# Encoder trunk with gated delta-rule mixing, memory attention, feed-forward and token gating

A Trainium2 kernel in raw Bass, and a series of changes to it. Each change is traced through the code, then its result is given.

Weights stream in 512-column blocks of eight slabs; act copies each slab into `w_hi`, dve writes the remainder into `w_lo`, and pe multiplies both into PSUM. Slabs are ordered by `hi_ready`, `slabs_split` and `slab_used`, and four auxiliary PSUM banks turn over through `aux_filled` and `aux_drained`. A loop of three groups computes a two-direction delta-rule mixer for four heads each, with pe on products, act on activations, dve on elementwise work and reductions, and pool on inverse roots, gate products and clearing. Memory attention, output projections, feed-forward halves and a gated mixing layer follow. All engines run their own programs, and counted semaphores, with per-group offsets inside that loop, order the shared buffers.

## The inputs

The reference program's inputs, by name, type and shape:

~~~text
x: float32 [1, 256, 2048]
mem: float32 [1, 256, 2048]
mem_norm_g: float32 [2048]
tok_norm_g: float32 [2, 2048]
dn_w_in: float32 [1, 2048, 6704]
dn_conv_w: float32 [1, 5, 4608]
dn_a_log: float32 [1, 2, 12]
dn_dt_bias: float32 [1, 2, 12]
dn_out_norm_g: float32 [1, 128]
gm_w_in: float32 [1, 2048, 3584]
gm_v_norm_g: float32 [1, 1536]
gm_w_s: float32 [1, 12, 128, 128]
gm_b_s: float32 [1, 12, 128]
mem_w_kv: float32 [2, 2048, 1024]
tok_w_out: float32 [2, 2048, 2048]
ffn_norm_g: float32 [2, 2048]
ffn_w1: float32 [2, 2048, 8192]
ffn_w2: float32 [2, 8192, 2048]
final_norm_g: float32 [2048]
~~~

## The kernel

This version passes the check below. Parts that the changes do not touch are left out, as marked.

~~~python
from contextlib import ExitStack
import numpy as np
import concourse.bass as bass
from concourse import mybir
F32 = mybir.dt.float32
F32R = mybir.dt.float32r
ACT = mybir.ActivationFunctionType
ALU = mybir.AluOpType
AX = mybir.AxisListType
P = 128
D = 2048
SEQ = 256
HD = 128
NH = 12
MIX = NH * HD
CONV = 5
CHUNK = 64
HID = 8192
NB = 512
KT = D // P
SLABS = 8
EPS = 1e-6
LEVELS = (2, 4, 8, 16, 32)
BIG = 1e30
C_ID, C_UP, C_LO, C_BLK, C_SEL, C_BIGF, C_BIGB, C_M1L, C_M1T, C_LEV, C_ONE = (
    0, 128, 256, 384, 512, 768, 896, 1024, 1152, 1280, 1600)
C_ALL = 1728
G_G, G_GC, G_EGC, G_EKD, G_BETA, G_CD = 0, 2, 4, 6, 8, 10
G_ROWS = 14
# ... lines 30 to 50 left out
R_KV, R_DN, R_QM, R_OUT = 0, 4, 16, (17, 52)
R_FFN = (21, 56)
R_GM = 45
R_END = 80
B_DN, B_QM, B_GM = 4, 16, 53
B_OUT = (17, 60)
B_FFN = (21, 64)
B_LAST = 95
A_SMALL, A_MEMN, A_KT, A_XN, A_GATE = 0, 2, 10, 14, 22
A_DN = 24
DN_AUX = 88
# ... lines 62 to 67 left out
A_WS = A_TN1 + 8
A_SG = A_WS + 3
# ... lines 70 to 73 left out
A_FFN = (A_FFN0, A_FFN1)
X_MEM, X_X, X_MIX0, X_FN0, X_TN1, X_MIX1, X_FN1 = range(7)
GN_MEM, GN_TOK, GN_FFN, GN_OUT, GN_BS = 0, 16, 48, 80, 81
N_SMALL = 93
def level_aux(l, direction, what):
    base = DI + 6 * l
    if l < len(LEVELS) - 1:
        return base + {("Y", 0): 0, ("Y", 1): 1, ("XY", 0): 2, ("YX", 0): 3, ("XY", 1): 4, ("YX", 1): 5}[what, direction]
    return base + {("Y", 0): 0, ("Y", 1): 1, ("YX", 0): 2, ("XY", 1): 3}[what, direction]
def step_aux(t, direction, what):
    base = DK + (0, 4, 10, 16)[t]
    if t == 0:
        return base + {("O", 0): 0, ("K", 0): 1, ("O", 1): 2, ("K", 1): 3}[what, direction]
    if t < 3:
        return base + {("W", 0): 0, ("W", 1): 1, ("O", 0): 2, ("K", 0): 3, ("O", 1): 4, ("K", 1): 5}[what, direction]
    return base + {("W", 0): 0, ("W", 1): 1, ("O", 0): 2, ("O", 1): 3}[what, direction]
def encoder_trunk(nc, x, mem, consts, mem_norm_g, tok_norm_g, dn_w_in, dn_conv_w, dn_a_log, dn_dt_bias,
# ... lines 91 to 94 left out
    def sem(name):
        if name not in sem_of:
            sem_of[name] = ctx.enter_context(nc.semaphore(name))
        return sem_of[name]
    def sb(stack, name, shape, dt=F32):
        return stack.enter_context(nc.sbuf_tensor(name, shape, dt))
    with ctx:
        cst = sb(ctx, "cst", [P, C_ALL])
        raw = sb(ctx, "raw", [P, 4, 2, NB])
        w_hi = sb(ctx, "w_hi", [P, 2, 2, NB], F32R)
        w_lo = sb(ctx, "w_lo", [P, 2, 2, NB], F32R)
        xT_hi = sb(ctx, "xT_hi", [P, KT, SEQ], F32R)
        xT_lo = sb(ctx, "xT_lo", [P, KT, SEQ], F32R)
        h = sb(ctx, "h", [P, 2, D])
        memKT = sb(ctx, "memKT", [P, 2, 4, SEQ])
        memV = sb(ctx, "memV", [P, 2, 2, NB])
        mix = sb(ctx, "mix", [P, 2, MIX])
        gains = sb(ctx, "gains", [P, N_SMALL])
        conv_w = sb(ctx, "conv_w", [P, 180])
        stat = sb(ctx, "stat", [P, 4])
        rstd = sb(ctx, "rstd", [P, 2])
        neg_half = sb(ctx, "neg_half", [P, 8])
        zeros = sb(ctx, "zeros", [P, CHUNK])
        banks = [ctx.enter_context(nc.psum_tensor(f"pair{i}", [P, NB], F32)) for i in range(4)]
        aux = [ctx.enter_context(nc.psum_tensor(f"aux{i}", [P, NB], F32)) for i in range(4)]
        dn = ExitStack()
        r1 = sb(dn, "r1", [P, 6192])
        tok = sb(dn, "tok", [P, 3, 2, NB])
        kqT = sb(dn, "kqT", [P, 2, 4, SEQ])
        Y = sb(dn, "Y", [P, 2, 8, P])
        attnT = sb(dn, "attnT", [P, 2, 2, 4, P])
        S = sb(dn, "S", [P, 2, 4, P])
        vn = sb(dn, "vn", [P, 2, 2, 4, P])
        o = sb(dn, "o", [P, 2, NB])
        gall = sb(dn, "gall", [P, 2 * G_ROWS, NH])
# ... lines 130 to 133 left out
        rows24 = sb(dn, "rows24", [P, 2, 24])
        ss = sb(dn, "ss", [P, 3, 2, 4])
        rs = sb(dn, "rs", [P, 3, 2, 4])
        before = ExitStack()
        wg_hi = sb(before, "wg_hi", [P, KT, 48], F32R)
# ... lines 139 to 148 left out
        NT = r1[:, 0:2048].rearrange("p (d m h i) -> p d m h i", d=2, m=2, h=4)
        XL = r1[:, 2048:4096].rearrange("p (d m h i) -> p d m h i", d=2, m=2, h=4)
        XT = r1[:, 4096:6144].rearrange("p (d m h i) -> p d m h i", d=2, m=2, h=4)
# ... lines 152 to 200 left out
        def filled(e, n, rounds=0):
            e.wait_ge(aux_filled[n % 4], rounds + (n // 4 + 1))
        def drained(e, n, rounds=0):
            e.wait_ge(aux_drained[n % 4], rounds + (n // 4 + 2))
        def may_fill(e, n, rounds=0):
            e.wait_ge(aux_drained[n % 4], rounds + (n // 4 + 1))
        def result(e, B):
            e.wait_ge(slab_used, B * 8 + 10)
        def residual(e, R):
            for m in range(2):
                e.wait_ge(result_drained[m], R + 2)
        def freed(ins, n):
            return ins.then_inc(aux_drained[n % 4], 1)
        def free_result(ins, m):
            return ins.then_inc(result_drained[m], 1)
        block = ctx.enter_context(nc.Block())
        @block.sync
        def _(sp):
# ... lines 219 to 235 left out
            def stream_ffn(layer):
                with sp.Fori(0, 2) as half:
# ... lines 238 to 240 left out
                    with sp.Fori(0, 4) as i:
                        for s in range(2 * SLABS):
                            B = half * 16 + i * 2 + (B_FFN[layer] + 8 + s // 8)
# ... lines 244 to 274 left out
            sp.dma_start(ws[:], gm_w_s[0].rearrange("g i j -> i g j")).then_inc(sem("ws_loaded"), 16)
            sp.dma_start(vgain[:], gm_v_norm_g[0:1].broadcast_to([P, MIX])).then_inc(sem("vgain_loaded"), 16)
            stream(gm_w_in[0], MIX, B_GM, 3)
            stream(gm_w_in[0], 0, B_GM + 3, 3)
# ... lines 279 to 282 left out
            sp.dma_start(final_gain, final_norm_g.rearrange("(a d) -> a d", a=1)
                         .broadcast_to([P, D])).then_inc(sem("final_gain_loaded"), 16)
            for m in range(2):
                sp.wait_ge(sem(f"output_ready{m}"), 1)
# ... lines 287 to 289 left out
        def _(pe):
# ... lines 291 to 318 left out
            def pair_transposes(n, src, p, rounds=0):
                transposes(n, [((k * 2 + m) * P, src[:, m, (2 * p + k) * P:(2 * p + k + 1) * P])
                               for k in range(2) for m in range(2)], rounds)
            def norm_transposes(fill, src, count):
                pe.wait_ge(sem("normalised"), count)
                for p in range(8):
                    pair_transposes(fill[p], src, p)
# ... lines 326 to 365 left out
            def deltanet(g):
# ... lines 367 to 371 left out
                def product(n, lhs, rhs, width, mats):
                    fill(n)
                    for i in range(mats):
                        mm = pe.matmul(bank(n)[:, i * width:(i + 1) * width], lhs(i), rhs(i), start=True, stop=True)
                    done(mm, n)
# ... lines 377 to 460 left out
                for m in range(2):
                    have(DD + 4 + m)
                for d in range(2):
                    for m in range(2):
                        product(DJ + 4 + 2 * d + m, lambda i: Wmat[d][:, m, i, :],
                                lambda i: tok[:, 2, m, i * P:(i + 1) * P], P, 4)
                yield
                for d in range(2):
                    pe.wait_ge(sem("qd_done"), g * 4 + 2 * (d + 1))
                    for hp in range(2):
                        transposes(A_DN + DJ + 8 + 2 * d + hp,
                                   [((2 * k + m) * P, qd[:, d, m, 2 * hp + k, :]) for k in range(2) for m in range(2)],
                                   rnd)
                yield
                for t in range(4):
                    place = [(t // 2, t % 2), ((3 - t) // 2, (3 - t) % 2)]
                    if t:
                        for d in range(2):
                            m, half = place[d]
                            have(step_aux(t - 1, d, "K"))
                            if t == 1 and d == 1:
                                have(DJ + 10)
                            product(step_aux(t, d, "W"), lambda i: negwT[:, d, i, m * P:(m + 1) * P],
                                    lambda i: S[:, d, i, :], P, 4)
                        yield
                    for d in range(2):
                        m, half = place[d]
                        n = step_aux(t, d, "O")
                        if t:
                            have(step_aux(t, d, "W"))
                        else:
                            pe.wait_ge(sem("v_new"), g * 20 + (d + 1))
                        fill(n)
                        for i in range(4):
                            if t:
                                pe.matmul(bank(n)[:, i * P:(i + 1) * P], qdT[d][:, i, m * P:(m + 1) * P], S[:, d, i, :],
                                          start=True, stop=False)
                            mm = pe.matmul(bank(n)[:, i * P:(i + 1) * P], attnT[:, d, m, i, :], vn[:, d, half, i, :],
                                           start=t == 0, stop=True)
                        done(mm, n)
# ... lines 501 to 512 left out
            def attention(layer, n0, R):
                for m in range(2):
                    pe.wait_ge(result_drained[m], R + 3)
                for hp in range(2):
                    pair_transposes(n0 + hp, q_mem, hp)
                for m in range(2):
                    for hp in range(2):
                        n = n0 + 2 + 2 * m + hp
                        drained(pe, n0 + hp)
                        may_fill(pe, n)
                        for k in range(2):
                            mm = pe.matmul(aux[n % 4][:, k * 256:(k + 1) * 256], q_memT[:, 2 * hp + k, m * P:(m + 1) * P],
                                           memKT[:, layer, 2 * hp + k, :], start=True, stop=True)
                        mm.then_inc(aux_filled[n % 4], 1)
                pe.wait_ge(sem("prob_ready"), 4 * layer + 4)
                for i in range(4):
                    transposes(n0 + 6 + i, [((mt * 2 + m) * P, prob[:, m, i, mt * P:(mt + 1) * P])
                                            for mt in range(2) for m in range(2)])
                for hp in range(2):
                    n = n0 + 10 + hp
                    drained(pe, n0 + 6 + 2 * hp)
                    drained(pe, n0 + 7 + 2 * hp)
                    may_fill(pe, n)
                    for k in range(2):
                        for mt in range(2):
                            mm = pe.matmul(aux[n % 4][:, k * 256:(k + 1) * 256],
                                           memV[:, layer, mt, (2 * hp + k) * P:(2 * hp + k + 1) * P],
                                           probT[:, mt, 2 * hp + k, :], start=mt == 0, stop=mt == 1)
                    mm.then_inc(aux_filled[n % 4], 1)
            def out_projection(layer):
                with pe.Fori(0, 2) as i:
                    for c in range(2):
                        R = R_OUT[layer] + c
                        proj_block(i * 2 + (B_OUT[layer] + c), i * 2 + R, R % 2, fill=mix_fill[layer])
            def hidden_transposes(layer, half, it, j):
                pe.wait_ge(sem("squared"), half * 8 + it * 2 + (16 * layer + j + 1))
                for q in range(2):
                    pair_transposes(A_FFN[layer] + 2 * j + q, relu[:, j], q, half * 4 + it)
# ... lines 551 to 561 left out
                    def down(i, c, between):
                        for s in range(16):
                            if s == 4 and between is not None:
                                between()
                            drained(pe, A_FFN[layer] + s, half * 4)
                            slab(half * 16 + i * 2 + (B_FFN[layer] + 8 + 2 * c + s // 8), s % 8,
                                 half * 12 + i + (R_FFN[layer] + 8 + c), (R_FFN[layer] + c) % 2, 2 * s,
                                 hid_hi, hid_lo, s == 15)
# ... lines 570 to 609 left out
        def _(act):
            def split(B, s):
                act.wait_ge(landed[s % 4], B * 32 + 16 * (s // 4 + 1))
                act.wait_ge(slab_used, B * 8 + (s + 1))
                act.activation(w_hi[:, s % 2], raw[:, s % 4], ACT.Copy).then_inc(hi_ready, 1)
            def head(B):
                for s in range(2):
                    split(B, s)
            def tail(B, between=None, at=5):
                for s in range(2, SLABS):
                    split(B, s)
                    if s == at and between is not None:
                        between()
            def copy_result(B, parity, m, dst, func=ACT.Copy):
                result(act, B)
                free_result(act.activation(dst, banks[2 * parity + m][:], func), m)
            def sum_squares(src, junk, m):
                act.activation(junk, src, ACT.Square, accum_out=stat[:, m:m + 1]).then_inc(sem(f"squares_summed{m}"), 1)
            def norm(r, xn):
                sum_squares(h[:, 0], xn[:, 0], 0)
                act.wait_ge(sem("rstd_ready"), 2 * r + 2)
                act.activation(xn[:, 0], h[:, 0], ACT.Copy, scale=rstd[:, 0:1]).then_inc(sem("normalised"), 1)
            def operand_hi(n, p, gain):
                filled(act, n)
                if gain is None:
                    act.activation(xT_hi[:, 2 * p:2 * p + 2, :], pair(n), ACT.Copy).then_inc(sem("xT_hi_ready"), 2)
                else:
                    for k in range(2):
                        c = gain + (2 * p + k) * (gain != GN_OUT)
                        act.activation(xT_hi[:, 2 * p + k, :], aux[n % 4][:, k * SEQ:(k + 1) * SEQ], ACT.Copy,
                                       scale=gains[:, c:c + 1]).then_inc(sem("xT_hi_ready"), 1)
            def copy_aux(n, dst, src):
                filled(act, n)
                freed(act.activation(dst, src, ACT.Copy), n)
# ... lines 644 to 683 left out
            def deltanet(g):
# ... lines 685 to 695 left out
                    act.activation(conv[:, 4 * X:4 * X + 4, :], conv[:, 4 * X:4 * X + 4, :], ACT.Silu
                                   ).then_inc(sem("silu_done"), 1)
                for m in range(2):
                    act.wait_ge(result_drained[m], g * 4 + (R_DN + 6))
                act.activation(proj[:, 3], proj[:, 3], ACT.Silu).then_inc(sem("silu_done"), 1)
                yield
                for n in range(4):
                    fil(DD + n)
                    if n >= 2:
                        act.wait_ge(sem("head_sums"), g * 6 + (n - 1))
                    act.activation(sq[:, n % 2], bank(DD + n)[:].rearrange("p (h i) -> p h i", h=4), ACT.Square
                                   ).then_inc(sem("head_squares"), 1)
                for m in range(2):
                    fil(DD + 4 + m)
                    free(act.activation(tok[:, 2, m], bank(DD + 4 + m)[:], ACT.Copy), DD + 4 + m)
                yield
                for X in range(2):
                    for hp in range(2):
                        n = DE + 2 * X + hp
# ... lines 715 to 745 left out
            with act.Fori(0, 3) as g:
                for c in range(4):
                    B = g * 4 + (B_DN + c)
# ... lines 749 to 753 left out
            def attention(layer, n0, B, parity):
                copy_result(B, parity, 0, q_mem[:, 0, :])
                for hp in range(2):
                    copy_aux(n0 + hp, q_memT[:, 2 * hp:2 * hp + 2, :], src=pair(n0 + hp))
                for j in range(4):
                    n = n0 + 2 + j
                    act.wait_ge(sem("score_max"), 8 * layer + 2 * (j + 1))
                    for k in range(2):
                        c = 2 * j + k
                        e = act.activation(prob[:, j // 2, 2 * (j % 2) + k, :], aux[n % 4][:, k * SEQ:(k + 1) * SEQ],
                                           ACT.Exp, bias=nmax[:, c:c + 1], scale=HD ** -0.5, accum_out=asum[:, c:c + 1])
                        if k == 0:
                            e.then_inc(sem("exp_half"), 1)
                        else:
                            freed(e, n)
                for i in range(4):
                    n = n0 + 6 + i
                    copy_aux(n, probT[:, :, i, :], src=pair(n))
                for hp in range(2):
                    operand_hi(n0 + 10 + hp, 6 + hp, None)
# ... lines 774 to 783 left out
            def ffn_half(layer, half, last=False):
                def up(it, j, between):
                    tail(half * 16 + it * 2 + (B_FFN[layer] + j), between)
                    head(half * 16 + it * 2 + (B_FFN[layer] + j + 1))
                    copy_result(half * 16 + it * 2 + (B_FFN[layer] + j), (R_FFN[layer] + j) % 2, 0,
                                relu[:, j, 0, :], ACT.Relu)
                up(0, 0, None)
                with act.Fori(0, 3) as it:
                    up(it, 1, lambda: hidden(layer, half, it, 0))
                    up(it + 1, 0, lambda: hidden(layer, half, it, 1))
                up(3, 1, lambda: hidden(layer, half, 3, 0))
                tail(half * 16 + (B_FFN[layer] + 8), lambda: hidden(layer, half, 3, 1))
                with act.Fori(0, 7) as i:
                    head(half * 16 + i + (B_FFN[layer] + 9))
                    tail(half * 16 + i + (B_FFN[layer] + 9))
                if not last:
                    head(half * 16 + (B_FFN[layer] + 16))
            tail(B_QM)
            head(B_QM + 1)
            attention(0, A_ATT0, B_QM, R_QM % 2)
            for p in range(6):
                operand_hi(A_MIX0 + p, p, GN_OUT)
            out_projection(0)
            residual(act, R_FFN[0])
            norm(2, xn_late)
            for p in range(8):
                operand_hi(ffn_fill[0][p], p, GN_FFN)
            with act.Fori(0, 2) as half:
# ... lines 812 to 816 left out
            for dst, b0 in ((vg, 0), (ug, 3)):
                for i in range(3):
                    B = B_GM + b0 + i
                    tail(B)
                    head(B + 1)
                    for m in range(2):
                        copy_result(B, (R_GM + b0 + i) % 2, m, dst[:, m, i * NB:(i + 1) * NB], ACT.Gelu_apprx_tanh)
                if b0 == 0:
                    for m in range(2):
# ... lines 826 to 847 left out
        def _(dve):
# ... lines 849 to 853 left out
            def split(B, s):
                dve.wait_ge(hi_ready, B * 8 + (s + 1))
                dve.wait_ge(slab_used, B * 8 + (s + 1))
                dve.tensor_tensor(w_lo[:, s % 2], raw[:, s % 4], w_hi[:, s % 2].bitcast(F32), ALU.subtract
                                  ).then_inc(slabs_split, 1)
            def head(B):
                for s in range(2):
                    split(B, s)
            def tail(B, between=None, at=5):
                for s in range(2, SLABS):
                    split(B, s)
                    if s == at and between is not None:
                        between()
            def copy_result(B, parity, m, dst):
                result(dve, B)
                free_result(dve.tensor_copy(dst, banks[2 * parity + m][:]), m)
            def norm(r, xn):
                dve.tensor_tensor_reduce(out=xn[:, 1], in0=h[:, 1], in1=h[:, 1], scale=1.0, scalar=0.0, op0=ALU.mult,
                                         op1=ALU.add, accum_out=stat[:, 1:2]).then_inc(sem("squares_summed1"), 1)
                dve.wait_ge(sem("rstd_ready"), 2 * r + 2)
                dve.tensor_scalar(xn[:, 1], h[:, 1], rstd[:, 1:2], None, ALU.mult).then_inc(sem("normalised"), 1)
            def operand_lo(n, p, gain, hi_count):
                dve.wait_ge(sem("xT_hi_ready"), hi_count)
                if gain is None:
                    freed(dve.tensor_tensor(xT_lo[:, 2 * p:2 * p + 2, :], aux[n % 4][:].rearrange("p (k t) -> p k t", k=2),
                                            xT_hi[:, 2 * p:2 * p + 2, :].bitcast(F32), ALU.subtract), n)
                else:
                    for k in range(2):
                        c = gain + (2 * p + k) * (gain != GN_OUT)
                        e = dve.scalar_tensor_tensor(out=xT_lo[:, 2 * p + k, :], in0=aux[n % 4][:, k * SEQ:(k + 1) * SEQ],
                                                     scalar=gains[:, c:c + 1], in1=xT_hi[:, 2 * p + k, :].bitcast(F32),
                                                     op0=ALU.mult, op1=ALU.subtract)
                        if k == 0:
                            e.then_inc(sem("xT_lo_half"), 1)
                    freed(e, n)
            def rows(v, n):
                return v.unsqueeze(2).broadcast_to([P, 4, n])
            def over(v, n):
                return v.unsqueeze(1).broadcast_to([P, n, v.shape[1]])
# ... lines 893 to 917 left out
            dve.wait_ge(sem("gate_rows_loaded"), 32)
            dve.tensor_tensor(gtmp[:, 0], gt[:, :, 0:24], over(rows24[:, 1], 2), ALU.add).then_inc(steps, 1)
            dve.wait_ge(steps, 1)
            dve.tensor_scalar(gtmp[:, 1], gtmp[:, 0], -1.0, None, ALU.mult).then_inc(steps, 1)
# ... lines 922 to 925 left out
            dve.wait_ge(sem("gate_exps"), 4)
            dve.tensor_tensor(gtmp[:, 0], gtmp[:, 0], gtmp[:, 4], ALU.add).then_inc(steps, 1)
            dve.wait_ge(steps, 5)
            dve.tensor_tensor(gtmp[:, 0], gtmp[:, 0], over(rows24[:, 0], 2), ALU.mult).then_inc(steps, 1)
            dve.wait_ge(steps, 6)
            gm = lambda a: gall[:, 2 * a:2 * a + 4, :].rearrange("p (m d) h -> p m (d h)", m=2)
            dve.tensor_scalar(gm(G_G), gtmp[:, 0], -1.0, None, ALU.mult).then_inc(steps, 1)
            dve.tensor_scalar(gtmp[:, 3], gtmp[:, 3], 1.0, None, ALU.add).then_inc(steps, 1)
            dve.wait_ge(steps, 8)
            dve.reciprocal(gm(G_BETA), gtmp[:, 3]).then_inc(steps, 1)
# ... lines 936 to 943 left out
            def deltanet(g):
# ... lines 945 to 953 left out
                for X in range(3):
                    have(DA + 2 * X)
                    have(DA + 2 * X + 1)
                    for tap in range(CONV):
                        for c in range(4):
# ... lines 959 to 961 left out
                            if tap == 0:
                                e = dve.tensor_scalar(conv[:, ct], src, w, None, ALU.mult)
                            else:
                                dve.wait_ge(taps, g * 60 + (20 * X + 4 * (tap - 1) + c + 1))
                                e = dve.scalar_tensor_tensor(out=conv[:, ct], in0=src, scalar=w, in1=conv[:, ct],
                                                             op0=ALU.mult, op1=ALU.add)
                            e.then_inc(taps, 1)
                yield
                for n in range(4):
                    dve.wait_ge(sem("head_squares"), g * 4 + (n + 1))
                    dve.tensor_reduce(ss[:, n // 2, n % 2], sq[:, n % 2], AX.X, ALU.add).then_inc(sem("head_sums"), 1)
                    if n % 2:
                        X = n // 2
                        f = float(HD) if X == 0 else 1.0
                        dve.wait_ge(sem("head_sums"), g * 6 + (3 * X + 2))
                        dve.tensor_scalar(ss[:, X], ss[:, X], f, f * EPS, ALU.mult, ALU.add
                                          ).then_inc(sem("head_sums"), 1)
                for n in range(4):
                    dve.wait_ge(sem("head_rstd"), g * 2 + (n // 2 + 1))
                    free(dve.tensor_tensor(tok[:, n // 2, n % 2].rearrange("p (h i) -> p h i", h=4), heads(DD + n),
                                           rows(rs[:, n // 2, n % 2], P), ALU.mult), DD + n)
                yield
                for f in range(4):
                    fil(DF + f)
                    dve.wait_ge(sem("decay_operands"), g * 8 + (2 * f + 2))
                    free(dve.tensor_tensor(NT[:, f // 2, f % 2], heads(DF + f), g_big[:, f % 2], ALU.subtract), DF + f)
                yield
                dve.wait_ge(sem("decay_ready"), g * 4 + 4)
                dve.wait_ge(sem("head_sums"), g * 6 + 6)
                for m in range(2):
                    for hp in range(2):
                        n = DG + 2 * m + hp
                        fil(n)
                        view = bank(n)[:].rearrange("p (k two i) -> p k two i", k=2, two=2)
                        for d in range(2):
                            dve.tensor_tensor(attnT[:, d, m, 2 * hp:2 * hp + 2, :], view[:, :, 0, :],
                                              NT[:, d, m, 2 * hp:2 * hp + 2, :], ALU.mult).then_inc(sem("attn_ready"), 1)
                        dve.wait_ge(sem("attn_ready"), g * 8 + (2 * (2 * m + hp) + 2))
# ... lines 1000 to 1010 left out
                for d in range(2):
                    for m in range(2):
                        n = DH + 2 * d + m
                        fil(n)
                        if d == 0:
                            free(dve.tensor_tensor(XL[:, 0, m], heads(n), over(cst[:, C_M1L:C_M1L + P], 4), ALU.mult), n)
                            have(n)
                            dve.tensor_tensor(XL[:, 0, m], XL[:, 0, m], over(ident, 4), ALU.add).then_inc(x0, 1)
                        else:
                            dve.tensor_tensor(XT[:, 1, m], heads(n), over(cst[:, C_M1T:C_M1T + P], 4), ALU.mult
                                              ).then_inc(x0, 1)
                            dve.wait_ge(x0, g * 6 + (3 + 2 * m))
                            dve.tensor_tensor(XT[:, 1, m], XT[:, 1, m], over(ident, 4), ALU.add).then_inc(x0, 1)
                yield
                for l, s in enumerate(LEVELS):
# ... lines 1026 to 1031 left out
                    for d in range(2):
                        n = level_aux(l, d, "Y")
                        fil(n)
                        dve.wait_ge(sem("y_zeroed"), g * 10 + (2 * l + d + 1))
                        free(dve.tensor_tensor(halves(Y[:, d])[:, :, :, 0, :], got(n), mask, ALU.mult), n)
                    yield
# ... lines 1038 to 1055 left out
                for t in range(4):
                    place = [(t // 2, t % 2), ((3 - t) // 2, (3 - t) % 2)]
                    for d in range(2):
                        m, half = place[d]
                        R = slice(half * CHUNK, (half + 1) * CHUNK)
                        if t == 0:
                            have(DJ + 4 + 2 * d + m)
                            dve.tensor_copy(vn[R, d, half], u[R, d, m]).then_inc(sem("v_new"), 1)
                        else:
                            n = step_aux(t, d, "W")
# ... lines 1066 to 1074 left out
                    for d in range(2):
                        m, half = place[d]
                        R = slice(half * CHUNK, (half + 1) * CHUNK)
                        n = step_aux(t, d, "O")
                        fil(n)
                        if t < 2:
                            free(dve.tensor_copy(o[R, m], bank(n)[R, :]), n)
                        else:
                            have(step_aux(3 - t, 1 - d, "O"))
                            free(dve.tensor_tensor(o[R, m], o[R, m], bank(n)[R, :], ALU.add), n)
                        if t == 3:
                            continue
                        n = step_aux(t, d, "K")
                        fil(n)
                        if t == 0:
                            free(dve.tensor_copy(S[:, d], heads(n)), n)
                        else:
                            for i in range(4):
                                e = dve.scalar_tensor_tensor(out=S[:, d, i], in0=S[:, d, i],
                                                             scalar=gs[:, 2 * (G_CD + 2 * m + half) + d, i:i + 1],
                                                             in1=heads(n)[:, i, :], op0=ALU.mult, op1=ALU.add)
                                if i < 3:
                                    e.then_inc(sem("state_part"), 1)
                            free(e, n)
                    yield
                for m in range(2):
                    dve.wait_ge(sem("out_squares"), g * 2 + (m + 1))
                    dve.tensor_reduce(ss[:, 2, m], sq[:, m], AX.X, ALU.add).then_inc(sem("out_sums"), 1)
                dve.wait_ge(sem("out_sums"), g * 3 + 2)
                dve.tensor_scalar(ss[:, 2], ss[:, 2], 1.0 / HD, EPS, ALU.mult, ALU.add).then_inc(sem("out_sums"), 1)
                dve.wait_ge(sem("out_rstd"), g + 1)
                for m in range(2):
                    om = o[:, m].rearrange("p (h i) -> p h i", h=4)
                    dve.tensor_tensor(om, om, rows(rs[:, 2, m], P), ALU.mult).then_inc(sem("out_normed"), 1)
                dve.wait_ge(sem("silu_done"), g * 4 + 4)
                for m in range(2):
                    dve.wait_ge(sem("out_normed"), g * 2 + (m + 1))
                    dve.tensor_tensor(mix[:, m, bass.ds(g * NB, NB)], o[:, m], proj[:, 3, m], ALU.mult
                                      ).then_inc(sem("mixed"), 1)
                dve.wait_ge(sem("mixed"), g * 2 + 2)
            with dve.Fori(0, 3) as g:
                for c in range(4):
                    B = g * 4 + (B_DN + c)
                    tail(B)
                    head(g * 4 + (B_DN + c + 1))
                    copy_result(B, c % 2, 1, proj[:, c, 1, :])
                for _ in deltanet(g):
                    pass
            def attention(layer, n0, B, parity, hi_count):
                copy_result(B, parity, 1, q_mem[:, 1, :])
                for j in range(4):
                    n = n0 + 2 + j
                    filled(dve, n)
                    dve.tensor_reduce(amax[:, 2 * j:2 * j + 2], aux[n % 4][:].rearrange("p (k t) -> p k t", k=2),
                                      AX.X, ALU.max).then_inc(sem("score_max"), 1)
                    dve.wait_ge(sem("score_max"), 8 * layer + 2 * j + 1)
                    dve.tensor_scalar(nmax[:, 2 * j:2 * j + 2], amax[:, 2 * j:2 * j + 2], -(HD ** -0.5), None, ALU.mult
                                      ).then_inc(sem("score_max"), 1)
                for j in range(4):
                    drained(dve, n0 + 2 + j)
                dve.reciprocal(arec[:], asum[:]).then_inc(sem("sum_inverse"), 1)
                dve.wait_ge(sem("sum_inverse"), layer + 1)
                for j in range(4):
                    t = prob[:, j // 2, 2 * (j % 2):2 * (j % 2) + 2, :]
                    dve.tensor_tensor(t, t, arec[:, 2 * j:2 * j + 2].unsqueeze(2).broadcast_to([P, 2, SEQ]), ALU.mult
                                      ).then_inc(sem("prob_ready"), 1)
                for hp in range(2):
                    operand_lo(n0 + 10 + hp, 6 + hp, None, hi_count + 2 * (hp + 1))
# ... lines 1143 to 1160 left out
            def ffn_half(layer, half, last=False):
                def up(it, j, between):
                    B = half * 16 + it * 2 + (B_FFN[layer] + j)
# ... lines 1164 to 1173 left out
                def down(i, c, between=None, end=False):
                    B = half * 16 + i * 2 + (B_FFN[layer] + 8 + 2 * c)
                    tail(B, between)
                    head(half * 16 + i * 2 + (B_FFN[layer] + 9 + 2 * c))
                    tail(half * 16 + i * 2 + (B_FFN[layer] + 9 + 2 * c))
                    if not end:
                        head(half * 16 + i * 2 + (B_FFN[layer] + 10 + 2 * c))
                    add_result(half * 16 + i * 2 + (B_FFN[layer] + 9 + 2 * c), (R_FFN[layer] + c) % 2, i + c)
                down(0, 0, lambda: hidden(layer, half, 3, 1))
                down(0, 1)
                down(2, 0)
                down(2, 1, end=last)
            dve.wait_ge(sem("mixed"), 6)
            tail(B_QM)
            head(B_QM + 1)
            attention(0, A_ATT0, B_QM, R_QM % 2, 32)
            for p in range(6):
                operand_lo(A_MIX0 + p, p, GN_OUT, 36 + 2 * (p + 1))
            dve.wait_ge(sem("x_loaded"), 32)
            out_projection(0)
            residual(dve, R_FFN[0])
            norm(2, xn_late)
            for p in range(8):
                operand_lo(ffn_fill[0][p], p, GN_FFN, 48 + 2 * (p + 1))
# ... lines 1198 to 1203 left out
            for i in range(7):
                tail(B_GM + i)
                head(B_GM + i + 1)
                if i == 3:
                    dve.wait_ge(sem("vgain_loaded"), 16)
# ... lines 1209 to 1237 left out
            dve.tensor_tensor_reduce(out=xn_late[:, 1], in0=h[:, 1], in1=h[:, 1], scale=1.0, scalar=0.0, op0=ALU.mult,
                                     op1=ALU.add, accum_out=stat[:, 1:2]).then_inc(sem("squares_summed1"), 1)
            dve.wait_ge(sem("final_gain_loaded"), 16)
            dve.wait_ge(sem("rstd_ready"), 14)
# ... lines 1242 to 1244 left out
        def _(pool):
            def inverse_root(dst, src, width, mult, eps, name, first):
                pool.tensor_scalar(dst, src, mult, eps, ALU.mult, ALU.add).then_inc(sem(name), 1)
                pool.wait_ge(sem(name), first + 1)
                pool.tensor_tensor(dst, dst, neg_half[:, 0:width], ALU.pow).then_inc(sem(name), 1)
            def norm(r, width=D):
                for m in range(2):
                    pool.wait_ge(sem(f"squares_summed{m}"), r + 1)
                inverse_root(rstd[:], stat[:, 0:2], 2, 1.0 / width, EPS, "rstd_ready", 2 * r)
            pool.memset(neg_half[:], -0.5).then_inc(sem("filled_constants"), 1)
            for d in range(2):
                for half in range(2):
                    pool.wait_ge(sem("filled_constants"), 2 * d + half + 1)
                    other = slice((1 - half) * CHUNK, (2 - half) * CHUNK)
                    pool.memset(vn[other, d, half], 0.0).then_inc(sem("filled_constants"), 1)
            pool.wait_ge(sem("filled_constants"), 5)
            pool.memset(zeros[:], 0.0).then_inc(sem("filled_constants"), 1)
            pool.wait_ge(sem("filled_constants"), 6)
            norm(0)
            norm(1)
            pool.wait_ge(sem("gate_steps"), 12)
            pool.wait_ge(sem("gate_exps"), 7)
            def deltanet(g):
                rnd = g * (DN_AUX // 4)
                fil = lambda n: filled(pool, A_DN + n, rnd)
                have = lambda n: drained(pool, A_DN + n, rnd)
                heads = lambda v: v.unsqueeze(2).broadcast_to([P, 4, P])
                over = lambda v: v.unsqueeze(1).broadcast_to([P, 4, P])
                def zero(dst):
                    z = zeros[:, 0:dst.shape[2]].unsqueeze(1).broadcast_to([P, dst.shape[1], dst.shape[2]])
                    pool.tensor_tensor(dst, z, z, ALU.add).then_inc(sem("y_zeroed"), 1)
                for c in (0, 2 + SEQ):
                    pool.memset(xpad[:, :, c:c + 2], 0.0).then_inc(sem("padded"), 1)
                pool.tensor_copy(gs[:], gall[:, :, bass.ds(g * 4, 4)]).then_inc(sem("group_gates"), 1)
                pool.wait_ge(sem("group_gates"), g + 1)
                yield
                for X in range(2):
                    pool.wait_ge(sem("head_sums"), g * 6 + (3 * X + 3))
                    pool.tensor_tensor(rs[:, X].rearrange("p m h -> p (m h)"), ss[:, X].rearrange("p m h -> p (m h)"),
                                       neg_half[:], ALU.pow).then_inc(sem("head_rstd"), 1)
                yield
                for f in range(4):
                    d, m = f // 2, f % 2
                    if f >= 2:
                        have(DF + f - 2)
                    c = (C_UP, C_LO)[d]
                    pool.tensor_tensor(g_up[:, f % 2], over(cst[:, c:c + P]), heads(gs[:, 2 * (G_G + m) + d, :]), ALU.mult
                                       ).then_inc(sem("decay_operands"), 1)
                    c = (C_BIGF, C_BIGB)[d]
                    pool.tensor_tensor(g_big[:, f % 2], over(cst[:, c:c + P]), heads(gs[:, 2 * (G_GC + m) + d, :]), ALU.add
                                       ).then_inc(sem("decay_operands"), 1)
                yield
# ... lines 1297 to 1301 left out
                for d in range(2):
                    for m in range(2):
                        have(DG + 2 * m)
                        have(DG + 2 * m + 1)
                        dst, c = ((XT[:, 0, m], C_M1T), (XL[:, 1, m], C_M1L))[d]
                        n = g * 8 + (4 * d + 2 * m + 1)
                        pool.tensor_tensor(dst, NT[:, d, m], over(cst[:, c:c + P]), ALU.mult).then_inc(sem("x0_pool"), 1)
                        pool.wait_ge(sem("x0_pool"), n)
                        pool.tensor_tensor(dst, dst, over(ident), ALU.add).then_inc(sem("x0_pool"), 1)
                yield
                for l, s in enumerate(LEVELS):
                    for d in range(2):
                        if l == 0:
                            have(DF + 3)
                            zero(Y[:, d].rearrange("p x (two s) -> p (x two) s", s=CHUNK))
                        else:
                            fil(level_aux(l - 1, d, "YX"))
                            zero(Y[:, d].rearrange("p x (b two s) -> p (x b) two s", two=2, s=s)[:, :, 1, :])
                    yield
                for d in range(2):
                    fil(level_aux(4, d, ("YX", "XY")[d]))
                    for m in range(2):
                        pool.tensor_tensor(keg[:, d, m], tok[:, 1, m].rearrange("p (h i) -> p h i", h=4),
                                           heads(gs[:, 2 * (G_EGC + m) + d, :]), ALU.mult).then_inc(sem("keg_done"), 1)
                yield
                fil(DJ + 7)
                for d in range(2):
                    for m in range(2):
                        pool.tensor_tensor(kdec[d][:, m], tok[:, 1, m].rearrange("p (h i) -> p h i", h=4),
                                           heads(gs[:, 2 * (G_EKD + m) + d, :]), ALU.mult).then_inc(sem("kdec_done"), 1)
                yield
                pool.wait_ge(sem("out_sums"), g * 3 + 3)
                pool.tensor_tensor(rs[:, 2].rearrange("p m h -> p (m h)"), ss[:, 2].rearrange("p m h -> p (m h)"),
                                   neg_half[:], ALU.pow).then_inc(sem("out_rstd"), 1)
                pool.wait_ge(sem("mixed"), g * 2 + 2)
            with pool.Fori(0, 3) as g:
                for _ in deltanet(g):
                    pass
            def square_hidden(layer, half, it, j):
                for m in range(2):
                    pool.wait_ge(result_drained[m], half * 12 + it * 2 + (R_FFN[layer] + j + 3))
                t = relu[:, j].rearrange("p m n -> p (m n)")
                pool.tensor_tensor(t, t, t, ALU.mult).then_inc(sem("squared"), 1)
# ... lines 1345 to 1359 left out
_INS = ["x", "mem", "mem_norm_g", "tok_norm_g", "dn_w_in", "dn_conv_w", "dn_a_log", "dn_dt_bias", "dn_out_norm_g",
        "gm_w_in", "gm_v_norm_g", "gm_w_s", "gm_b_s", "mem_w_kv", "tok_w_out", "ffn_norm_g", "ffn_w1", "ffn_w2",
        "final_norm_g"]
def kernel(**inputs):
# ... lines 1364 to 1367 left out
    for name in _INS:
        a = np.ascontiguousarray(inputs[name])
        arrays[f"in_{name}"] = a
        args[name] = nc.dram_tensor(f"in_{name}", a.shape, mybir.dt.from_np(a.dtype), kind="ExternalInput").ap()
    arrays["in_consts"] = shape_constants()
    args["consts"] = nc.dram_tensor("in_consts", (P, C_ALL), F32, kind="ExternalInput").ap()
    out = nc.dram_tensor("out_0", (1, SEQ, D), F32, kind="ExternalOutput").ap()
# ... lines 1375 to 1378 left out
~~~

## The check

Each version is built for the chip and then run in the instruction-level simulator with its race detector on. The run must end, and the outputs must be finite and agree with the reference within bounds. A version can fail by a data race (a PSUM bank conflict among them), a semaphore race, a deadlock, NaN or inf, wrong values, a read of memory that it has not written, or a refusal by the build. The simulator fills memory that was never written with NaN and refuses most reads of bytes that still belong to an earlier tile.

## Change 1, to the kernel above

~~~diff
--- before.py
+++ after.py
@@ -702,7 +702,7 @@
                 for n in range(4):
                     fil(DD + n)
                     if n >= 2:
-                        act.wait_ge(sem("head_sums"), g * 6 + (n - 1))
+                        act.wait_ge(sem("head_sums"), g * 4 + (n - 1))
                     act.activation(sq[:, n % 2], bank(DD + n)[:].rearrange("p (h i) -> p h i", h=4), ACT.Square
                                    ).then_inc(sem("head_squares"), 1)
                 for m in range(2):
@@ -798,8 +798,6 @@
                     tail(half * 16 + i + (B_FFN[layer] + 9))
                 if not last:
                     head(half * 16 + (B_FFN[layer] + 16))
-            tail(B_QM)
-            head(B_QM + 1)
             attention(0, A_ATT0, B_QM, R_QM % 2)
             for p in range(6):
                 operand_hi(A_MIX0 + p, p, GN_OUT)
~~~

The change lowers the count in act's head_sums wait before the Square into sq from six to four per group, and drops act's tail(B_QM) and head(B_QM + 1) before attention. Two things are to be checked: whether each Square into sq[:, n % 2] waits, in every group, for the dve reduction of its old contents, and whether hi_ready reaches every count that dve's split of B_QM waits for.

Per group dve increments `head_sums` six times: four `tensor_reduce` and, under `if n % 2:`, two `tensor_scalar`. The edited wait `g * 4 + (n - 1)` asks for 1 and 2 in group 0, the reductions of `sq[:, 0]` and `sq[:, 1]`. In group 1 it asks for 5 and 6, which group 0 alone supplies. `fil(DD + n)` waits only for pe's fill of another bank. So the Square of `n == 2` waits neither for the reduction of `sq[:, 0]` nor for the Square of `n == 0` to finish, which that reduction would have shown through `head_squares`. Two writes of `sq[:, 0]` stand unordered, and the reduction may sum the wrong squares: a data race in group 1.

act's `split` adds one to `hi_ready` per slab. Without `tail(B_QM)`, slab 2 of block 16 never supplies 16 * 8 + 3 = 131, for which dve's `split` waits, while act waits in `copy_result` for `slab_used` at 138. That is a second fault, a deadlock, but the groups precede `attention`, so the race is met first.

Verdict: it fails with a data race.

Result: the version failed with a data race.

~~~text
RaceCondition: Single-core race (core 0)
WRITE(attnT) without proper synchronization with prior op WRITE(attnT) which is Activation instruction #207, but this WRITE is only synchronized with Activation instructions through #204.
Prior Instruction I-8714 : ACT Activation wait:S[aux_filled2]>=R[Activation_tmp_8688] out=[dt.float32@attnT_set:[[2048, 128], [1, 512]]] in=[dt.float32@aux2_set:[[512, 128], [1, 512]], 0, 1, 0] func=ActivationFunctionType.Square  update:S[head_squares]++1
Current Instruction I-8723 : ACT Activation wait:S[head_sums]>=R[Activation_tmp_8720] out=[dt.float32@attnT_set:[[2048, 128], [1, 512]]] in=[dt.float32@aux0_set:[[512, 128], [1, 512]], 0, 1, 0] func=ActivationFunctionType.Square  update:S[head_squares]++1
~~~

## Change 2, to the kernel above

This one passes the check and is taken as given; a later change starts from it.

~~~diff
--- before.py
+++ after.py
@@ -1251,6 +1251,8 @@
                 for m in range(2):
                     pool.wait_ge(sem(f"squares_summed{m}"), r + 1)
                 inverse_root(rstd[:], stat[:, 0:2], 2, 1.0 / width, EPS, "rstd_ready", 2 * r)
+            def constants_filled():
+                pool.wait_ge(sem("filled_constants"), 5)
             pool.memset(neg_half[:], -0.5).then_inc(sem("filled_constants"), 1)
             for d in range(2):
                 for half in range(2):
~~~

## Change 3, on top of change 2

~~~diff
--- before.py
+++ after.py
@@ -702,7 +702,7 @@
                 for n in range(4):
                     fil(DD + n)
                     if n >= 2:
-                        act.wait_ge(sem("head_sums"), g * 6 + (n - 1))
+                        act.wait_ge(sem("head_sums"), g * 4 + (n - 1))
                     act.activation(sq[:, n % 2], bank(DD + n)[:].rearrange("p (h i) -> p h i", h=4), ACT.Square
                                    ).then_inc(sem("head_squares"), 1)
                 for m in range(2):
@@ -970,14 +970,8 @@
                 for n in range(4):
                     dve.wait_ge(sem("head_squares"), g * 4 + (n + 1))
                     dve.tensor_reduce(ss[:, n // 2, n % 2], sq[:, n % 2], AX.X, ALU.add).then_inc(sem("head_sums"), 1)
-                    if n % 2:
-                        X = n // 2
-                        f = float(HD) if X == 0 else 1.0
-                        dve.wait_ge(sem("head_sums"), g * 6 + (3 * X + 2))
-                        dve.tensor_scalar(ss[:, X], ss[:, X], f, f * EPS, ALU.mult, ALU.add
-                                          ).then_inc(sem("head_sums"), 1)
                 for n in range(4):
-                    dve.wait_ge(sem("head_rstd"), g * 2 + (n // 2 + 1))
+                    dve.wait_ge(sem("head_rstd"), g * 4 + 2 * (n // 2 + 1))
                     free(dve.tensor_tensor(tok[:, n // 2, n % 2].rearrange("p (h i) -> p h i", h=4), heads(DD + n),
                                            rows(rs[:, n // 2, n % 2], P), ALU.mult), DD + n)
                 yield
@@ -987,7 +981,7 @@
                     free(dve.tensor_tensor(NT[:, f // 2, f % 2], heads(DF + f), g_big[:, f % 2], ALU.subtract), DF + f)
                 yield
                 dve.wait_ge(sem("decay_ready"), g * 4 + 4)
-                dve.wait_ge(sem("head_sums"), g * 6 + 6)
+                dve.wait_ge(sem("head_sums"), g * 4 + 4)
                 for m in range(2):
                     for hp in range(2):
                         n = DG + 2 * m + hp
@@ -1100,9 +1094,7 @@
                 for m in range(2):
                     dve.wait_ge(sem("out_squares"), g * 2 + (m + 1))
                     dve.tensor_reduce(ss[:, 2, m], sq[:, m], AX.X, ALU.add).then_inc(sem("out_sums"), 1)
-                dve.wait_ge(sem("out_sums"), g * 3 + 2)
-                dve.tensor_scalar(ss[:, 2], ss[:, 2], 1.0 / HD, EPS, ALU.mult, ALU.add).then_inc(sem("out_sums"), 1)
-                dve.wait_ge(sem("out_rstd"), g + 1)
+                dve.wait_ge(sem("out_rstd"), g * 2 + 2)
                 for m in range(2):
                     om = o[:, m].rearrange("p (h i) -> p h i", h=4)
                     dve.tensor_tensor(om, om, rows(rs[:, 2, m], P), ALU.mult).then_inc(sem("out_normed"), 1)
@@ -1259,9 +1251,7 @@
                     pool.wait_ge(sem("filled_constants"), 2 * d + half + 1)
                     other = slice((1 - half) * CHUNK, (2 - half) * CHUNK)
                     pool.memset(vn[other, d, half], 0.0).then_inc(sem("filled_constants"), 1)
-            pool.wait_ge(sem("filled_constants"), 5)
-            pool.memset(zeros[:], 0.0).then_inc(sem("filled_constants"), 1)
-            pool.wait_ge(sem("filled_constants"), 6)
+            constants_filled()
             norm(0)
             norm(1)
             pool.wait_ge(sem("gate_steps"), 12)
@@ -1272,18 +1262,18 @@
                 have = lambda n: drained(pool, A_DN + n, rnd)
                 heads = lambda v: v.unsqueeze(2).broadcast_to([P, 4, P])
                 over = lambda v: v.unsqueeze(1).broadcast_to([P, 4, P])
-                def zero(dst):
-                    z = zeros[:, 0:dst.shape[2]].unsqueeze(1).broadcast_to([P, dst.shape[1], dst.shape[2]])
-                    pool.tensor_tensor(dst, z, z, ALU.add).then_inc(sem("y_zeroed"), 1)
                 for c in (0, 2 + SEQ):
+                    constants_filled()
                     pool.memset(xpad[:, :, c:c + 2], 0.0).then_inc(sem("padded"), 1)
                 pool.tensor_copy(gs[:], gall[:, :, bass.ds(g * 4, 4)]).then_inc(sem("group_gates"), 1)
                 pool.wait_ge(sem("group_gates"), g + 1)
                 yield
                 for X in range(2):
-                    pool.wait_ge(sem("head_sums"), g * 6 + (3 * X + 3))
-                    pool.tensor_tensor(rs[:, X].rearrange("p m h -> p (m h)"), ss[:, X].rearrange("p m h -> p (m h)"),
-                                       neg_half[:], ALU.pow).then_inc(sem("head_rstd"), 1)
+                    pool.wait_ge(sem("head_sums"), g * 4 + (2 * X + 2))
+                    f = float(HD) if X == 0 else 1.0
+                    constants_filled()
+                    inverse_root(rs[:, X].rearrange("p m h -> p (m h)"), ss[:, X].rearrange("p m h -> p (m h)"), 8,
+                                 f, f * EPS, "head_rstd", g * 4 + 2 * X)
                 yield
                 for f in range(4):
                     d, m = f // 2, f % 2
@@ -1315,10 +1305,13 @@
                     for d in range(2):
                         if l == 0:
                             have(DF + 3)
-                            zero(Y[:, d].rearrange("p x (two s) -> p (x two) s", s=CHUNK))
+                            constants_filled()
+                            pool.memset(Y[:, d], 0.0).then_inc(sem("y_zeroed"), 1)
                         else:
                             fil(level_aux(l - 1, d, "YX"))
-                            zero(Y[:, d].rearrange("p x (b two s) -> p (x b) two s", two=2, s=s)[:, :, 1, :])
+                            constants_filled()
+                            pool.memset(Y[:, d].rearrange("p x (b two s) -> p x b two s", two=2, s=s)[:, :, :, 1, :], 0.0
+                                        ).then_inc(sem("y_zeroed"), 1)
                     yield
                 for d in range(2):
                     fil(level_aux(4, d, ("YX", "XY")[d]))
@@ -1332,9 +1325,10 @@
                         pool.tensor_tensor(kdec[d][:, m], tok[:, 1, m].rearrange("p (h i) -> p h i", h=4),
                                            heads(gs[:, 2 * (G_EKD + m) + d, :]), ALU.mult).then_inc(sem("kdec_done"), 1)
                 yield
-                pool.wait_ge(sem("out_sums"), g * 3 + 3)
-                pool.tensor_tensor(rs[:, 2].rearrange("p m h -> p (m h)"), ss[:, 2].rearrange("p m h -> p (m h)"),
-                                   neg_half[:], ALU.pow).then_inc(sem("out_rstd"), 1)
+                pool.wait_ge(sem("out_sums"), g * 2 + 2)
+                constants_filled()
+                inverse_root(rs[:, 2].rearrange("p m h -> p (m h)"), ss[:, 2].rearrange("p m h -> p (m h)"), 8,
+                             1.0 / HD, EPS, "out_rstd", g * 2)
                 pool.wait_ge(sem("mixed"), g * 2 + 2)
             with pool.Fori(0, 3) as g:
                 for _ in deltanet(g):
~~~

The change moves the scaling of ss from dve into pool's inverse_root, renumbers the affected waits, and clears Y by memset instead of adding zeros. Two things are to be checked: whether every wait on head_sums, head_rstd, out_sums and out_rstd matches the increments now made per group, and whether the memsets clear the same elements of Y as zero did, before dve fills it.

`head_sums` now rises by 4 per group, one per `tensor_reduce`. act's `g * 4 + (n - 1)` asks for the reduction of `n - 2`, pool's `g * 4 + (2 * X + 2)` for both of `X`, dve's `g * 4 + 4` for all. `inverse_root` increments twice, so `head_rstd` rises by 4 and `out_rstd` by 2. Its inner wait, `first + 1`, puts the pow behind the scaling; dve's `g * 4 + 2 * (n // 2 + 1)` and `g * 2 + 2` ask for the pow. `out_sums` rises by 2, and pool waits for `g * 2 + 2`. The factors `f`, `f * EPS` and `1.0 / HD`, `EPS` are unchanged, and `neg_half` is 8 wide. Without the memset of `zeros`, `filled_constants` ends at 5, the count that `constants_filled` waits for.

`Y[:, d]` holds 8 by 128 elements per partition. At `l == 0` the old view and the memset both cover all 1024. Later, both views take index 1 of `two` for every `x` and `b`: 512 elements. Each memset increments `y_zeroed` once, 10 per group, and dve's `g * 10 + (2 * l + d + 1)` stands before its write. `have(DF + 3)` and `fil(...)` still precede the clearing.

Verdict: it passes the check.

Result: the version passed the check.

## Change 4, on top of change 3

~~~diff
--- before.py
+++ after.py
@@ -114,7 +114,6 @@
         stat = sb(ctx, "stat", [P, 4])
         rstd = sb(ctx, "rstd", [P, 2])
         neg_half = sb(ctx, "neg_half", [P, 8])
-        zeros = sb(ctx, "zeros", [P, CHUNK])
         banks = [ctx.enter_context(nc.psum_tensor(f"pair{i}", [P, NB], F32)) for i in range(4)]
         aux = [ctx.enter_context(nc.psum_tensor(f"aux{i}", [P, NB], F32)) for i in range(4)]
         dn = ExitStack()
@@ -478,8 +477,9 @@
                         for d in range(2):
                             m, half = place[d]
                             have(step_aux(t - 1, d, "K"))
-                            if t == 1 and d == 1:
-                                have(DJ + 10)
+                            if t == 1:
+                                for n in (DJ + 2 * d, DJ + 2 * d + 1, DJ + 8 + 2 * d, DJ + 9 + 2 * d):
+                                    have(n)
                             product(step_aux(t, d, "W"), lambda i: negwT[:, d, i, m * P:(m + 1) * P],
                                     lambda i: S[:, d, i, :], P, 4)
                         yield
@@ -798,8 +798,6 @@
                     tail(half * 16 + i + (B_FFN[layer] + 9))
                 if not last:
                     head(half * 16 + (B_FFN[layer] + 16))
-            tail(B_QM)
-            head(B_QM + 1)
             attention(0, A_ATT0, B_QM, R_QM % 2)
             for p in range(6):
                 operand_hi(A_MIX0 + p, p, GN_OUT)
@@ -1176,8 +1174,6 @@
                 down(2, 0)
                 down(2, 1, end=last)
             dve.wait_ge(sem("mixed"), 6)
-            tail(B_QM)
-            head(B_QM + 1)
             attention(0, A_ATT0, B_QM, R_QM % 2, 32)
             for p in range(6):
                 operand_lo(A_MIX0 + p, p, GN_OUT, 36 + 2 * (p + 1))
@@ -1243,15 +1239,11 @@
                 for m in range(2):
                     pool.wait_ge(sem(f"squares_summed{m}"), r + 1)
                 inverse_root(rstd[:], stat[:, 0:2], 2, 1.0 / width, EPS, "rstd_ready", 2 * r)
-            def constants_filled():
-                pool.wait_ge(sem("filled_constants"), 5)
             pool.memset(neg_half[:], -0.5).then_inc(sem("filled_constants"), 1)
             for d in range(2):
-                for half in range(2):
-                    pool.wait_ge(sem("filled_constants"), 2 * d + half + 1)
-                    other = slice((1 - half) * CHUNK, (2 - half) * CHUNK)
-                    pool.memset(vn[other, d, half], 0.0).then_inc(sem("filled_constants"), 1)
-            constants_filled()
+                pool.memset(vn[CHUNK:P, d, 0], 0.0).then_inc(sem("filled_constants"), 1)
+                pool.memset(vn[0:CHUNK, d, 1], 0.0).then_inc(sem("filled_constants"), 1)
+            pool.wait_ge(sem("filled_constants"), 5)
             norm(0)
             norm(1)
             pool.wait_ge(sem("gate_steps"), 12)
@@ -1263,7 +1255,6 @@
                 heads = lambda v: v.unsqueeze(2).broadcast_to([P, 4, P])
                 over = lambda v: v.unsqueeze(1).broadcast_to([P, 4, P])
                 for c in (0, 2 + SEQ):
-                    constants_filled()
                     pool.memset(xpad[:, :, c:c + 2], 0.0).then_inc(sem("padded"), 1)
                 pool.tensor_copy(gs[:], gall[:, :, bass.ds(g * 4, 4)]).then_inc(sem("group_gates"), 1)
                 pool.wait_ge(sem("group_gates"), g + 1)
@@ -1271,7 +1262,6 @@
                 for X in range(2):
                     pool.wait_ge(sem("head_sums"), g * 4 + (2 * X + 2))
                     f = float(HD) if X == 0 else 1.0
-                    constants_filled()
                     inverse_root(rs[:, X].rearrange("p m h -> p (m h)"), ss[:, X].rearrange("p m h -> p (m h)"), 8,
                                  f, f * EPS, "head_rstd", g * 4 + 2 * X)
                 yield
@@ -1305,11 +1295,9 @@
                     for d in range(2):
                         if l == 0:
                             have(DF + 3)
-                            constants_filled()
                             pool.memset(Y[:, d], 0.0).then_inc(sem("y_zeroed"), 1)
                         else:
                             fil(level_aux(l - 1, d, "YX"))
-                            constants_filled()
                             pool.memset(Y[:, d].rearrange("p x (b two s) -> p x b two s", two=2, s=s)[:, :, :, 1, :], 0.0
                                         ).then_inc(sem("y_zeroed"), 1)
                     yield
@@ -1326,7 +1314,6 @@
                                            heads(gs[:, 2 * (G_EKD + m) + d, :]), ALU.mult).then_inc(sem("kdec_done"), 1)
                 yield
                 pool.wait_ge(sem("out_sums"), g * 2 + 2)
-                constants_filled()
                 inverse_root(rs[:, 2].rearrange("p m h -> p (m h)"), ss[:, 2].rearrange("p m h -> p (m h)"), 8,
                              1.0 / HD, EPS, "out_rstd", g * 2)
                 pool.wait_ge(sem("mixed"), g * 2 + 2)
~~~

The change removes zeros, constants_filled and the waits between vn memsets, widens pe's waits at t == 1, and drops tail(B_QM) and head(B_QM + 1) from act and dve. Two things are to be checked: whether negwT and qdT are completely written before pe reads them at t == 1, and whether every slab of B_QM is still split into w_hi and w_lo.

At `t == 1` pe now calls `have` on four fills per direction; for `d == 1` these still include `DJ + 10`. Fills `DJ + 8` to `DJ + 11` hold the transposes of `qd`, issued before the loop over `t`. Waits are only added there, so no order on `negwT` or `qdT` is lost.

`tail(B_QM)` split slabs 2 to 7 of block 16. Without it act and dve go straight to `copy_result`, which waits for `slab_used` at 16 * 8 + 10 = 138, a count that needs those slabs. That is a deadlock, but it lies behind all three groups.

Pool breaks at its start. `pool.memset(neg_half[:], -0.5)` covers 128 partitions, so Q7 core 4 writes 64 to 79. `pool.memset(vn[CHUNK:P, d, 0], 0.0)` covers 64 partitions from 64; core k serves partitions 16k to 16k + 15 of an instruction, counted from its first partition, so core 0 writes 64 to 79. The Trainium skill's GPSIMD Engine Reference states that consecutive Pool instructions are no barrier between cores. With the wait for 1 gone, cores 0 and 4 can write the same partitions together. `neg_half` and `vn` are different buffers, but two cores writing the same 16 partitions at the same time can corrupt data, and the race detector reports it: a data race.

Verdict: it fails with a data race.

Result: the version failed with a data race.

~~~text
RaceCondition: Serialization hazard (Pool instruction with Q7 core 4 writing SBUF partitions 64-79 then Pool instruction with Q7 core 0 writing SBUF partitions 64-79): the earlier instruction is Pool instruction #5 and engine Pool is only synchronized with Pool instructions through #4 when the current instruction issues; two Q7 cores both reading, or both writing, the same 16 SBUF partitions at the same time can corrupt data and hang the Pool engine (seen on trn2 hardware). Make the Pool engine wait for the earlier instruction's completion before it issues the current one.
Earlier instruction:
I-13956 :  PL Memset out=[dt.float32@neg_half_set:[[8, 128], [1, 8]]] mode=Const constant=3204448256  update:S[filled_constants]++1
Current instruction:
[cut]
~~~

## Change 5, to the kernel above

~~~diff
--- before.py
+++ after.py
@@ -987,7 +987,7 @@
                     free(dve.tensor_tensor(NT[:, f // 2, f % 2], heads(DF + f), g_big[:, f % 2], ALU.subtract), DF + f)
                 yield
                 dve.wait_ge(sem("decay_ready"), g * 4 + 4)
-                dve.wait_ge(sem("head_sums"), g * 6 + 6)
+                dve.wait_ge(sem("head_sums"), g * 4 + 4)
                 for m in range(2):
                     for hp in range(2):
                         n = DG + 2 * m + hp
~~~

The change lowers the count in dve's head_sums wait before the attnT products from g * 6 + 6 to g * 4 + 4. Two things are to be checked: whether everything dve touches after this wait is ordered in each group by the new count or by other waits such as head_rstd, and whether the new count fits the head_sums increments made per group.

Six dve instructions per group increment `head_sums`: four `tensor_reduce`, which read `sq`, and two `tensor_scalar`, which rewrite `ss`. The last brings it to `g * 6 + 6`. At `X == 1` pool waits for `g * 6 + (3 * X + 3)`, the same number, before its pow, and that pow brings `head_rstd` to `g * 2 + 2`. dve waits for `g * 2 + (n // 2 + 1)`, which is `g * 2 + 2` at `n == 2`, before it writes `tok`. This line stands earlier in dve's program than the edited one, so all six instructions are complete once it passes. act's Squares are covered by dve's `head_squares` waits up to `g * 4 + 4`. For the `attnT` products, `decay_ready` at `g * 4 + 4` and `fil(n)` are untouched.

The edited wait asks for 4, 8 and 12 in groups 0, 1 and 2. By the chain above `head_sums` then stands at 6, 12 and 18. The wait passes at once in every group, so it neither blocks dve nor carries an order that is needed.

Verdict: it passes the check.

Result: the version passed the check.
